# A change to a kernel

A Trainium2 kernel in raw Bass. Each change is traced through the code before it is run; then its result is given, and at the end why.

## The inputs

From the reference program:

~~~python
D_MODEL = 1024
BATCH = 1
SEQ = 256
DEPTH = 2
HEAD_DIM = 64
N_HEADS = D_MODEL // HEAD_DIM
D_FF = 4 * D_MODEL
DECAY_LORA = 64
AAA_LORA = 64
GATE_LORA = 160
N_SHIFT_MIX = 6
BLOCK_Q = 128
N_A_LAYERS = DEPTH // 2
N_B_LAYERS = DEPTH - N_A_LAYERS
NORM_EPS = 1e-6
GN_EPS = 64e-5
N_MIXERS = 2
NEG = -1e30
D_FF_2 = 4 * D_MODEL
RET_HEADS = 4
RET_DK = D_MODEL // RET_HEADS
RET_DV = 2 * RET_DK
RET_CHUNK = 128
RET_THETA = 10000.0
RET_IN = 2 * RET_HEADS * RET_DK + 2 * RET_HEADS * RET_DV
MOBA_HEADS = 8
MOBA_DH = D_MODEL // MOBA_HEADS
MOBA_BLOCK = 256
MOBA_TOPK = 3
MOBA_QCHUNK = 8
ROPE_THETA = 500000.0
ROPE_DIM = MOBA_DH // 4
MOBA_IN = 3 * MOBA_HEADS * MOBA_DH
_drawn_inputs = setup_inputs
def setup_inputs(seed=0):
    out = dict(first_inputs(seed))
    for name, value in second_inputs(seed + 1).items():
        if name != "x":
            out[name + "_2"] = value
    return out
def setup_inputs(seed=0):
    import zlib
    import numpy as np
    out = dict(_drawn_inputs(seed))
    spreads = {}
    factors = {'rwkv_w1': 8.0,
     'rwkv_w2': 8.0,
     'rwkv_a0': 2.977,
     'rwkv_a1': 3.052,
     'rwkv_a2': 3.171,
     'rwkv_k_k': 4.025,
     'rwkv_lnx_w': 2.787,
     'rwkv_lnx_b': 5.155,
     'kv_norm_g': 2.99,
     'k_norm_g': 5.84,
     'attn_norm_g': 5.918,
     'q_norm_g': 6.089,
     'ln_mlp_post_1_2': 2.787,
     'ln_mix_post_1_2': 2.904}
    for name, (base, spread) in spreads.items():
        noise = np.random.default_rng([zlib.crc32(name.encode()), seed]).standard_normal(out[name].shape)
        drawn = base * np.exp(spread * noise) if base else spread * noise
        out[name] = __import__('jax').numpy.asarray(drawn.astype(out[name].dtype))
    for name, factor in factors.items():
        out[name] = (out[name] * factor).astype(out[name].dtype)
    return out
~~~

## The kernel

This version passes the check below. Parts that the changes do not touch are left out, as marked.

~~~python
from contextlib import ExitStack
import numpy as np
import concourse.bass as bass
from concourse import mybir
F32 = mybir.dt.float32
F32R = mybir.dt.float32r
ACT = mybir.ActivationFunctionType
ALU = mybir.AluOpType
AXX = mybir.AxisListType.X
P = 128
D = 1024
T = 256
FF = 4096
MT = T // P
KT = D // P
RAW_RING, SPLIT_RING = 4, 2
# ... lines 17 to 22 stand in the diff
ROPE = 32
NORM_EPS, GN_EPS = 1e-6, 64e-5
NEG = -1e30
GEMMS = [("k", 8, 2), ("v", 8, 2), ("r", 8, 2), ("rwo", 8, 2), ("mlp0", 0, 0),
# ... lines 27 to 29 left out
READER = {"r": "act", "k": "act", "v": "act", "rwo": "sum", "fk": "act", "fv": "act", "fq": "act",
# ... lines 31 to 50 left out
U0, CHUNK0, READ_COUNT, UNITS = plan()
# ... lines 52 to 55 left out
TURNS = [("rwkv", "rwkv_norm_g", 8, True, 0), ("rwo", None, 8, False, 0), ("mlp0", "mlp_norm_g0", 8, True, 0),
# ... lines 57 to 74 left out
FEEDS = ("rwo", "mlp0", "kv", "attn", "mlp1", "ret", "mlp2", "moba", "mlp3")
def turn_bank(name, b):
    return (6, 7, 4, 5)[b] if name in FEEDS else 4 + b % 4
def constants():
    f = np.float32
    i = np.arange(P)
    c = {"ident": np.eye(P, dtype=f)}
# ... lines 82 to 94 stand in the diff
    c["head_spread"] = (i[:, None] == (32 * (h // 2 % 4) + 2 * (h // 8) + h % 2)[None, :]).astype(f)
    c["head_blocks"] = (i[:, None] // HD == i[None, :] // HD).astype(f)
    c["ones_row"] = np.ones((1, KT * T), f)
    causal = np.where(i[:, None] >= i[None, :], 0.0, NEG).astype(f)
    c["causal"] = np.concatenate([causal, np.zeros((P, P), f), causal], 1)
    h = np.arange(RET_H, dtype=f)
    lg = np.log(1.0 - 2.0 ** (-5.0 - h.astype(np.float64)))
    t = np.arange(T)
# ... lines 103 to 117 left out
CONST_KEEP = ["ident", "pair_masks", "scan_masks", "head_window", "head_blocks", "causal"]
def build(nc, a, out):
    with ExitStack() as ctx:
        def sb(name, shape, dt=F32):
            return ctx.enter_context(nc.sbuf_tensor(name, shape, dt))
        def sem(name):
            return ctx.enter_context(nc.semaphore(name))
# ... lines 125 to 131 left out
        keep = {n: sb(f"c_{n}", list(a[n].shape)) for n in CONST_KEEP if n != "causal"}
        ident = keep["ident"]
# ... lines 134 to 139 left out
        psum = [ctx.enter_context(nc.psum_tensor(f"bank{i}", [P, 512], F32)) for i in range(8)]
        def at(off, *dims):
            n = int(np.prod(dims))
            assert off + n <= NA, (off, dims)
            v = arena[:, off:off + n]
            names = "abcd"[:len(dims)]
            if len(dims) == 1:
                return v
            return v.rearrange(f"p ({' '.join(names)}) -> p {' '.join(names)}", **dict(zip(names, dims)))
# ... lines 149 to 160 left out
        bonus = small[:, 32:64]
# ... lines 162 to 177 left out
        E1, E2 = at(8240, KT * 2, LW), at(0, KT * 2, LW)
        kkT, sqT, rn = at(10496, KT, T), at(12544, KT, T), at(22784, T)
# ... lines 180 to 186 stand in the diff
        KB = at(9264, 4, P)
        KKSQ = at(14592, KT, T)
# ... lines 189 to 191 left out
        BONUS = raw[:, 2].rearrange("p k (a t) -> p (k a) t", a=2)
# ... lines 193 to 218 left out
        raw_landed = [sem(f"raw_landed{i}") for i in range(RAW_RING)]
        hi_done, lo_done, unit_used = sem("hi_done"), sem("lo_done"), sem("unit_used")
        acc_read = {"act": sem("acc_read_act"), "dve": sem("acc_read_dve")}
        spread_in = sem("spread_in")
        x_in = [sem(f"x_in{i}") for i in range(4)]
        ident_in, const_in, vecs_in, lora_in = sem("ident_in"), sem("const_in"), sem("vecs_in"), sem("lora_in")
        lnrow_in, fox_in, ret_in, moba_in = sem("lnrow_in"), sem("fox_in"), sem("ret_in"), sem("moba_in")
        post_in, out_done = sem("post_in"), sem("out_done")
        ss_done, ms_done, sd_done, rstd_done, xn_ready = (sem(n) for n in (
            "ss_done", "ms_done", "sd_done", "rstd_done", "xn_ready"))
        xn_act = sem("xn_act")
        turned, turned_hi, turned_lo, hT_ready = sem("turned"), sem("turned_hi"), sem("turned_lo"), sem("hT_ready")
        residual, eps_ready = sem("residual"), sem("eps_ready")
        row_ready, half_done = sem("row_ready"), sem("half_done")
        pss_done, pms_done, psd_done, ptmp_done = (sem(n) for n in (
            "pss_done", "pms_done", "psd_done", "ptmp_done"))
        up_done, up_low, up_sum, square_done, h_hi, h_lo = (sem(n) for n in (
            "up_done", "up_low", "up_sum", "square_done", "h_hi", "h_lo"))
        dve_step, pool_step = sem("dve_step"), sem("pool_step")
        first_mixed, first_hi, first_lo, mixed, mix_hi, mix_lo, lora1, lora1_act, lora2, lora2_read = (sem(n) for n in (
            "first_mixed", "first_hi", "first_lo", "mixed", "mix_hi", "mix_lo", "lora1", "lora1_act", "lora2", "lora2_read"))
        lw_ready, centred, exps_ready, sq_ready, sums_ready, sums_ms, sums_sd, rn_ready, rn_spread, spread_read = (
            sem(n) for n in ("lw_ready", "centred", "exps_ready", "sq_ready", "sums_ready", "sums_ms", "sums_sd",
                             "rn_ready", "rn_spread", "spread_read"))
        bonus_prod, bonus_sum, bonus_read, prepared, rho_ready, scale_ready = (sem(n) for n in (
            "bonus_prod", "bonus_sum", "bonus_read", "prepared", "rho_ready", "scale_ready"))
# ... lines 245 to 253 stand in the diff
                "keys_turned", "keys_ready", "state_prod", "state_ready"))
        kappa_ready, cleared = sem("kappa_ready"), sem("cleared")
        y_centred, y_squared, gn_ms, gn_sd, y_done, gate_ready = (sem(n) for n in (
            "y_centred", "y_squared", "gn_ms", "gn_sd", "y_done", "gate_ready"))
        wf_hi, wf_lo, f_prod, f_z, f_abs, f_ln, negc_ready, zeroed, bias_in = (sem(n) for n in (
            "wf_hi", "wf_lo", "f_prod", "f_z", "f_abs", "f_ln", "negc_ready", "zeroed", "bias_in"))
        logits, masked, maxed, expd, e_turned, pt_ready, av_prod, att_out = (sem(n) for n in (
            "logits", "masked", "maxed", "expd", "e_turned", "pt_ready", "av_prod", "att_out"))
        rope_swapped, rope_cos, roped = sem("rope_swapped"), sem("rope_cos"), sem("roped")
        rotated, scores, decayed, ret_prod, ret_ss, ret_ms, ret_sd, ret_out = (sem(n) for n in (
            "rotated", "scores", "decayed", "ret_prod", "ret_ss", "ret_ms", "ret_sd", "ret_out"))
        block = ctx.enter_context(nc.Block())
# ... lines 266 to 268 left out
        def _(sp):
# ... lines 270 to 278 left out
            sp.dma_start(ident[:, :], a["ident"]).then_inc(ident_in, 16)
# ... lines 280 to 285 left out
            for n in CONST_KEEP[1:-1]:
                sp.dma_start(keep[n][:, :], a[n]).then_inc(const_in, 16)
# ... lines 288 to 307 left out
        def _(act):
            done = [0]
            def hi_unit(u):
# ... lines 311 to 313 left out
                act.activation(whi[:, u % SPLIT_RING], raw[:, u % RAW_RING], ACT.Copy).then_inc(hi_done, 1)
# ... lines 315 to 331 left out
            def norm_first():
# ... lines 333 to 336 left out
                for f in range(2):
                    s = slice(f * UN, (f + 1) * UN)
                    act.activation(XN[:, 1, s], X[:, 1, s], ACT.Copy, scale=norm_rstd[:, 1:2]).then_inc(xn_act, 1)
            def fetch(func):
                act.activation(small[:, 0:1], eps_col, func)
            def turn_hi(name, banks=None):
                i = TI[name]
                _, g, kt, _, half = TURNS[i]
# ... lines 345 to 371 left out
            def by_token(dst, func=ACT.Copy):
                return lambda n, j, b: act.activation(dst[:, j, n * UN:(n + 1) * UN], b[:, :], func,
                                                      scale=norm_rstd[:, j:j + 1])
# ... lines 375 to 433 left out
            def attention(a0, heads, L, E, PT, name):
                for h in range(heads + 1):
                    if h < heads:
# ... lines 437 to 439 left out
                        for m in range(MT):
                            c0, c1 = (0, P) if m == 0 else (P, 3 * P)
# ... lines 442 to 447 left out
                    if h >= 1:
# ... lines 449 to 452 left out
                        act.activation(PT[:, g % 2], psum[2 + g % 2][:, 0:384], ACT.Copy).then_inc(pt_ready, 1)
# ... lines 454 to 463 left out
            for b in range(4):
# ... lines 465 to 467 left out
                act.activation(XH[:, 2 * b:2 * b + 2], XM[0][:, 2 * b:2 * b + 2], ACT.Copy).then_inc(first_hi, 1)
            def mix_to_hi(order, half):
                act.wait_ge(mixed, order)
                act.activation(XH[:, half * KT:(half + 1) * KT], XM[order % 2], ACT.Copy).then_inc(mix_hi, 1)
# ... lines 472 to 479 left out
            act.activation(ta[0:LORA, :], psum[5][0:LORA, 0:T], ACT.Copy).then_inc(lora1_act, 1)
# ... lines 481 to 485 left out
            for q, (dst, bias) in enumerate(((sT, "w0"), (aT, "a0"))):
# ... lines 487 to 492 left out
                if q == 0:
                    act.wait_ge(lora2_read, 4)
                    act.wait_ge(mix_lo, 2)
                    act.activation(lwT, sT, ACT.Copy, scale=-float(np.exp(-0.5))).then_inc(lw_ready, 1)
# ... lines 497 to 499 left out
            act.activation(E2, Lx, ACT.Exp, scale=-1.0).then_inc(exps_ready, 1)
# ... lines 501 to 504 left out
            for b in range(4):
                act.wait_ge(lora2, 8 + b + 1)
                act.activation(G[:, b // 2, (b % 2) * UN:(b % 2 + 1) * UN], psum[4 + b][:, :], ACT.Copy)\
# ... lines 508 to 512 left out
            def corner(c):
                for f in range(2):
# ... lines 515 to 520 stand in the diff
            def group_norm(r):
                act.wait_ge(y_centred, r + 1)
                act.activation(YQ, Y[:, r // 2, (r % 2) * UN:(r % 2 + 1) * UN], ACT.Square).then_inc(y_squared, 1)
                act.wait_ge(gn_ms, r + 1)
                act.activation(gn_var, gn_var, ACT.Sqrt).then_inc(gn_sd, 1)
# ... lines 526 to 545 stand in the diff
                    act.activation(SR[g % 2], psum[4][:, 0:256], ACT.Copy, scale=-1.0).then_inc(rhs_ready, 1)
                    if c == 0:
                        act.wait_ge(keys_turned, g + 1)
                        act.activation(KB, psum[6][:, :].rearrange("p (h s) -> p h s", h=4), ACT.Copy)\
                            .then_inc(keys_ready, 1)
                    act.wait_ge(sa_prod, G_ + 1)
                    act.activation(SA[g % 2], psum[4][:, 256:512], ACT.Copy).then_inc(sa_ready, 1)
                    if c and g == 3:
# ... lines 554 to 559 stand in the diff
            hi_upto(U0["rwo"] + 4 + 1)
            turn_hi("mlp0", (0, 1))
            hi_upto(U0["rwo"] + 4 + 2)
# ... lines 563 to 587 left out
            act.activation(WFH, wf.rearrange("p k n -> p (k n)"), ACT.Copy).then_inc(wf_hi, 1)
# ... lines 589 to 593 left out
            act.activation(fl[0:NH, :], fl[0:NH, :], ACT.Exp, scale=-1.0).then_inc(f_abs, 1)
            act.wait_ge(f_abs, 2)
            act.activation(fl[0:NH, :], fl[0:NH, :], ACT.Ln, bias=1.0).then_inc(f_ln, 1)
# ... lines 597 to 663 left out
        def _(dve):
            done = [0]
            steps = [0]
            def step(ins):
                steps[0] += 1
                ins.then_inc(dve_step, 1)
                dve.wait_ge(dve_step, steps[0])
# ... lines 671 to 674 left out
            def lo_upto(n):
                while done[0] < min(n, UNITS):
                    lo_unit(done[0])
                    done[0] += 1
# ... lines 679 to 704 left out
            def turn_lo(name, banks=None):
                i = TI[name]
                _, g, kt, _, half = TURNS[i]
# ... lines 708 to 815 left out
            def attention(a0, heads, scale, L, CAUSAL, dh, O, name):
                per = 512 // (MT * dh)
                for h in range(heads + 4):
                    if h < heads:
# ... lines 820 to 822 left out
                        dve.scalar_tensor_tensor(L[:, h % 2], psum[h % 2][:, 0:384], scale, CAUSAL,
                                                 ALU.mult, ALU.add).then_inc(masked, 1)
                        dve.wait_ge(masked, a0 + h + 1)
                        for m in range(MT):
                            c0, c1 = (0, P) if m == 0 else (P, 3 * P)
# ... lines 828 to 848 left out
            def mix_to_lo(j, order, half):
                dve.wait_ge(mix_hi, j)
                s = slice(half * KT, (half + 1) * KT)
                dve.tensor_tensor(XL[:, s], XM[order % 2], XH[:, s].bitcast(F32), ALU.subtract).then_inc(mix_lo, 1)
            def first_to_lo(b):
                dve.wait_ge(first_hi, b + 1)
                s = slice(2 * b, 2 * b + 2)
                dve.tensor_tensor(XL[:, s], XM[0][:, s], XH[:, s].bitcast(F32), ALU.subtract).then_inc(first_lo, 1)
# ... lines 857 to 895 left out
            dve.tensor_tensor(Lx, Lx, mids.broadcast_to((P, 2 * KT, LW)), ALU.subtract).then_inc(centred, 1)
# ... lines 897 to 908 left out
            dve.scalar_tensor_tensor(kT, sqT, 1.0, kT, ALU.add, ALU.mult).then_inc(prepared, 1)
# ... lines 910 to 920 left out
            b16 = BE.rearrange("p k (c t) -> p (k c) t", c=2)
            step(dve.tensor_tensor(aT, kkT, aT, ALU.mult))
            dve.tensor_tensor(b16, b16, E2[:, :, 1:LW], ALU.mult).then_inc(prepared, 1)
# ... lines 924 to 955 stand in the diff
                    dve.wait_ge(y_prod, G_ - 1)
                if c == 0 and g < 2:
                    dve.wait_ge(cleared, g + 1)
                for h in range(4):
                    dve.wait_ge(pair_prod, 4 * G_ + h + 1)
                    b = psum[h][:, 0:3 * P].rearrange("p (b t) -> p b t", b=3)
                    for rows, ts in ((slice(0, HD), slice(0, HD)), (slice(0, P), slice(HD, P))):
                        ins = dve.tensor_tensor(M2[g % 2][rows, h, :, ts], b[rows, :, ts], pm[rows, :, ts], ALU.mult)
                    ins.then_inc(pair_masked, 1)
            def state(g):
                dve.wait_ge(state_prod, g + 1)
                for pp in range(2):
                    p = 2 * g + pp
                    dve.scalar_tensor_tensor(S0[:, p], psum[7][:, pp * P:(pp + 1) * P], state_scale[:, p:p + 1],
                                             keep["head_blocks"][:, :], ALU.mult, ALU.mult).then_inc(state_ready, 1)
            def group_norm(r, part):
                y2 = Y[:, r // 2, (r % 2) * UN:(r % 2 + 1) * UN]
                y = y2.rearrange("p (h d) -> p h d", h=8)
                if part == 0:
                    dve.wait_ge(y_ready, 2 * r + 2)
                    step(dve.tensor_reduce(gn_mean, y, AXX, ALU.add))
                    step(dve.tensor_scalar(gn_mean, gn_mean, 1.0 / HD, None, ALU.mult))
                elif part == 1:
                    dve.tensor_tensor(y, y, gn_mean.unsqueeze(2).broadcast_to((P, 8, HD)), ALU.subtract)\
                        .then_inc(y_centred, 1)
                elif part == 2:
                    dve.wait_ge(y_squared, r + 1)
                    step(dve.tensor_reduce(gn_var, YQ.rearrange("p (h d) -> p h d", h=8), AXX, ALU.add))
                    dve.tensor_scalar(gn_var, gn_var, 1.0 / HD, GN_EPS, ALU.mult, ALU.add).then_inc(gn_ms, 1)
                elif part == 3:
                    dve.wait_ge(gn_sd, r + 1)
                    step(dve.reciprocal(gn_var, gn_var))
                    step(dve.tensor_tensor(y, y, gn_var.unsqueeze(2).broadcast_to((P, 8, HD)), ALU.mult))
                elif part == 4:
                    dve.wait_ge(gate_ready, r + 1)
                    step(dve.tensor_tensor(y2, y2, G[:, r // 2, (r % 2) * UN:(r % 2 + 1) * UN], ALU.mult))
                else:
                    dve.tensor_tensor(y2, y2, V[:, r // 2, (r % 2) * UN:(r % 2 + 1) * UN], ALU.add)\
                        .then_inc(y_done, 1)
            def first_work(i):
                if i < 2:
                    dve.wait_ge(acc_read["act"], READ_COUNT[CHUNK0["r"] + i][1])
                    q = slice(i * KT, (i + 1) * KT)
                    dve.tensor_tensor(AR[:, q, 1], r16[:, q], E1[:, q, 1:LW], ALU.mult).then_inc(rho_ready, 1)
                elif i == 2:
                    dve.wait_ge(rho_ready, 2)
                    dve.wait_ge(kappa_ready, 1)
                    dve.wait_ge(lo_done, U0["rwo"])
                    for p in range(KT):
                        ins = dve.scalar_tensor_tensor(BONUS[:, p].rearrange("p (c t) -> p c t", c=2),
# ... lines 1006 to 1030 stand in the diff
                group_norm(3, part)
            turn_lo("rwo", (0, 1))
            for part in range(3, 6):
                group_norm(3, part)
            turn_lo("rwo", (2, 3))
            residual_chunks("rwo", "mlp0")
# ... lines 1037 to 1047 left out
            dve.tensor_tensor(WFL, wf.rearrange("p k n -> p (k n)"), WFH.bitcast(F32), ALU.subtract).then_inc(wf_lo, 1)
# ... lines 1049 to 1065 left out
            dve.tensor_scalar(fz[0:NH, :], fz[0:NH, :], fbias[0:NH, :], None, ALU.add).then_inc(f_z, 1)
# ... lines 1067 to 1082 left out
            dve.tensor_scalar(negc[0:NH, :], fc[0:NH, :], -8.0, None, ALU.mult).then_inc(negc_ready, 1)
# ... lines 1084 to 1097 left out
            for i, (name, dst) in enumerate((("rq", rQ), ("rk", rK))):
                for n in range(2):
# ... lines 1100 to 1103 left out
                    for j in range(2):
# ... lines 1105 to 1111 left out
                        dve.tensor_tensor(dst[:, h, 1], rB[s][:, 0], rA[s][:, 1], ALU.add).then_inc(rotated, 1)
# ... lines 1113 to 1123 left out
            def head_norm(h):
                dve.wait_ge(ret_ss, 2 * h + 2)
                s = ret_sums[:, 2 * h:2 * h + 2]
                dve.tensor_scalar(s, s, 1.0 / RET_DV, NORM_EPS, ALU.mult, ALU.add).then_inc(ret_ms, 1)
# ... lines 1128 to 1169 left out
            def rope(i, name, src, b):
# ... lines 1171 to 1178 left out
                dve.tensor_tensor(x, mTMP[0:ROPE], mTMP2[0:ROPE], ALU.add).then_inc(roped, 1)
# ... lines 1180 to 1197 left out
        @block.gpsimd
        def _(pool):
            pool.wait_ge(const_in, 16 * (len(CONST_KEEP) - 2))
            pool.wait_ge(lora2, 12)
            pool.dma_start(SPREAD.rearrange("p k f -> p (k f)"), a["head_spread"]).then_inc(spread_in, 16)
            pool.wait_ge(prepared, 2)
# ... lines 1204 to 1216 stand in the diff
                v, gt = V[:, c, cols], G[:, c, cols]
                v3 = v.rearrange("p (h d) -> p h d", h=8)
                bs = bonus[:, c * NH + (r % 2) * 8:c * NH + (r % 2) * 8 + 8]
# ... lines 1220 to 1222 left out
                pool.tensor_tensor(v3, v3, bs.unsqueeze(2).broadcast_to((P, 8, HD)), ALU.mult).then_inc(pool_step, 1)
                pool.wait_ge(pool_step, n + 1)
                pool.tensor_tensor(v, v, LNROW[:, 1, cols], ALU.add).then_inc(pool_step, 1)
# ... lines 1226 to 1228 left out
                pool.tensor_tensor(gt, gt, LNROW[:, 0, cols], ALU.mult).then_inc(gate_ready, 1)
            first_turn(0)
            pool.wait_ge(rho_ready, 2)
            pool.memset(M2[0][HD:P, :, :, 0:HD].rearrange("p h b t -> p (h b) t"), 0.0).then_inc(cleared, 1)
# ... lines 1233 to 1239 stand in the diff
            for r in range(4):
# ... lines 1241 to 1243 left out
            pool.dma_start(fbias[0:NH, :], a["f_bias"]).then_inc(fox_in, 16)
# ... lines 1245 to 1268 left out
        def _(pe):
# ... lines 1270 to 1356 left out
            def mlp(i, after):
                b, name, t0 = U0[f"mlp{i}"], f"mlp{i}", 4 * MLP_STEPS * i
                def up(u, j, kg):
                    pe.wait_ge(lo_done, u + 1)
                    for f in range(UK):
                        t = 4 * j + f
                        bank = psum[up_bank(t)]
# ... lines 1364 to 1415 left out
            def head_spread(i, r):
                pe.wait_ge(rn_ready, i + 1)
                pe.wait_ge(spread_in, 16 if i == 0 else 32)
                for p in range(KT):
                    q, j = p // 4, p % 4
                    rows = slice(32 * j, 32 * j + 32)
# ... lines 1422 to 1425 left out
            def attention(a0, heads, dh, q_of, k_of, E, PT, V_, name, O):
                per = 512 // (MT * dh)
                def head_logits(h):
                    if h >= 2:
                        pe.wait_ge(masked, a0 + h - 1)
                    for m in range(MT):
                        c0, n = (0, P) if m == 0 else (P, T)
# ... lines 1433 to 1518 left out
            def half_tiles(c, f, blk):
                rows, ts = slice(f * HD, (f + 1) * HD), slice(c * P + blk * HD, c * P + (blk + 1) * HD)
                return rows, ts, slice(blk * HD, (blk + 1) * HD)
            def prepare(c):
# ... lines 1523 to 1526 left out
                else:
                    pe.wait_ge(sa_ready, 4)
                    pe.wait_ge(y_ready, 4)
                    pe.wait_ge(keys_ready, 4)
                    pe.wait_ge(state_ready, 8)
# ... lines 1532 to 1545 stand in the diff
                        ins = pe.matmul(psum[f][0:HD, p * HD:(p + 1) * HD], BE[rows, p, ts], AR[rows, 2 * p + c, 0, HD:P],
                                        start=(p == 0), stop=(p == KT - 1))
# ... lines 1548 to 1560 stand in the diff
                    pe.wait_ge(pair_masked, 4 * G_)
                for pp in range(2):
                    p = 2 * g + pp
                    for s, src in enumerate((kT, BE)):
                        for f in range(2):
                            rows = slice(f * HD, (f + 1) * HD)
# ... lines 1567 to 1570 left out
                            else:
                                pe.matmul(b[:, 2 * P:3 * P], w, AR[rows, 2 * p + c, 1], start=False, stop=True)\
                                    .then_inc(pair_prod, 1)
            def carried(c, g, bank, which):
                for pp in range(2):
                    p = 2 * g + pp
                    pe.matmul(psum[bank][:, pp * P:(pp + 1) * P], AR[:, 2 * p + c, which], S0[:, p],
                              start=(pp == 0), stop=False)
# ... lines 1579 to 1587 stand in the diff
                            pe.wait_ge(corner_ready, 2 * c + f + 1)
                            if c == 0 and f == 0:
# ... lines 1590 to 1630 stand in the diff
                    pe.wait_ge(pair_masked, 4 * G_ + 4)
                    if G_:
# ... lines 1633 to 1671 left out
                        ins = pe.matmul(psum[5][:, h * HD:(h + 1) * HD], M2[g % 2][:, h, 2],
                                        SA[g % 2][:, h * HD:(h + 1) * HD], start=False, stop=(h == 3))
# ... lines 1674 to 1679 stand in the diff
                            o = psum[7][:, pp * P:(pp + 1) * P]
                            pe.matmul(o, KB[:, pp], SA[g % 2][:, pp * P:(pp + 1) * P], start=(pp == 0), stop=False)
# ... lines 1682 to 1685 left out
            turn("rwo", Y, (0, 1))
# ... lines 1687 to 1705 left out
            for k in range(KT):
                cols = slice(k * NH, (k + 1) * NH)
                pe.matmul(psum[5][0:NH, :], WFH[:, cols], XHL[:, k].rearrange("p h t -> p (h t)"), start=(k == 0), stop=False)
                pe.matmul(psum[5][0:NH, 0:T], WFL[:, cols], XH[:, k], start=False, stop=(k == KT - 1))
            spread_row(norm_rstd, 6, 0, NH).then_inc(f_prod, 1)
# ... lines 1711 to 1803 left out
def laid_out(i):
# ... lines 1805 to 1814 left out
    rows = {"lnx_w": f["rwkv_lnx_w"][0], "lnx_b": f["rwkv_lnx_b"][0]}
# ... lines 1816 to 1822 left out
    cols = np.arange(D).reshape(RET_H, P, 2).transpose(0, 2, 1).reshape(-1)
# ... lines 1824 to 1846 left out
~~~

## The check

Each version is built for the chip and then run in the instruction-level simulator with its race detector on. The run must end, and the outputs must be finite and agree with the reference within bounds. A version can fail by a data race, a semaphore race, a deadlock, NaN or inf, wrong values, a read of memory that it has not written, or a refusal by the build. The simulator fills memory that was never written with NaN and refuses most reads of bytes that still belong to an earlier tile. The race detector takes semaphore waits and drains, with what follows from them, as order. Queue order serves between TensorE's matmuls and transposes, except in the row-tile case below; on another engine it does not order a compute instruction's write after an earlier compute instruction's read, whatever the distance. It also counts as data races, when nothing orders them, two engines on one PSUM bank and 32-partition quadrant, reads included; two matmuls from different row tiles of one tiling mode into one bank and quadrant; and two Pool instructions in which different Q7 cores both read or both write the same 16 partitions, the cores being counted from each operand's start partition. A wait on an engine's compute instruction covers its earlier compute instructions. Most reads of SBUF or PSUM bytes last written under another tensor's name are refused, padding included.

## Change 1, to the kernel above

~~~diff
--- before.py
+++ after.py
@@ -17,6 +17,7 @@
 UK, UN = 4, 512
 NH = 16
 HD = 64
+SB = 32
 LORA, GATE = 64, 160
 RET_H, RET_DV = 4, 512
 MOBA_H, MOBA_D = 8, 128
@@ -82,13 +83,14 @@
     strict = (i[:, None] < i[None, :]).astype(f)
     incl = (i[:, None] <= i[None, :]).astype(f)
     c["pair_masks"] = np.concatenate([strict, incl, incl], 1)
-    j = np.arange(HD)
+    j = np.arange(SB)
     lm = []
-    for m in (1, 2, 4, 8, 16, 32):
+    for m in (1, 2, 4, 8, 16):
         b = j // m
         lm.append(((b[:, None] % 2 == 1) & (b[None, :] == b[:, None] - 1)).astype(f))
-    half = [strict[0:HD, 0:HD], -lm[0].T, -lm[0], np.eye(HD, dtype=f)] + lm[1:]
-    c["scan_masks"] = np.tile(np.concatenate(half, 1), (2, 1))
+    block = [strict[0:SB, 0:SB], -lm[0].T, -lm[0], np.eye(SB, dtype=f)] + lm[1:]
+    place = (np.arange(HD)[None, :] == (i % HD)[:, None]).astype(f)
+    c["scan_masks"] = np.concatenate([np.tile(np.concatenate(block, 1), (4, 1)), place], 1)
     c["head_window"] = np.zeros((P, 142), f)
     c["head_window"][i, 14 + i // HD] = 1.0
     h = np.arange(D) // HD
@@ -180,7 +182,13 @@
         AR = at(4128, KT * 2, 2, P)
         BE = aT
         Y = at(0, MT, D)
-        MB, X2, TI_, TT_ = (at(10496 + 1024 * i, 2, KT, HD) for i in range(4))
+        TI_, X2, T32, TT_ = (at(10496 + 1024 * i, 2, KT, HD) for i in range(4))
+        T32 = T32.rearrange("p f k s -> p f (k s)").rearrange("p f (w k s) -> p f w k s", w=2, s=SB)
+        TI32, TT32 = T32[:, :, 0], T32[:, :, 1]
+        A32 = TI_.rearrange("p f k s -> p f (k s)").rearrange("p f (w k s) -> p f w k s", w=2, s=SB)
+        MB, CA = A32[:, :, 0], A32[:, :, 1]
+        H32 = TT_.rearrange("p f k s -> p f (k s)").rearrange("p f (w k s) -> p f w k s", w=2, s=SB)
+        PM32, HN = H32[:, :, 0], H32[:, :, 1]
         PM = [at(1024, 2, KT, HD), at(8240, 2, KT, HD)]
         M2 = [at(14592, 4, 3, P), raw[:, 2].rearrange("p k n -> p (k n)")[:, UN:4 * UN].rearrange(
             "p (h b t) -> p h b t", h=4, b=3)]
@@ -245,9 +253,12 @@
         pair_prod, pair_masked, half_prod, half_masked, inv_prod, inv_doubled, step_prod, doubled = (sem(n) for n in (
             "pair_prod", "pair_masked", "half_prod", "half_masked", "inv_prod", "inv_doubled", "step_prod", "doubled"))
         beta_prod, beta_ready, turn_prod, ti_ready, tt_half, tt_ready, corner_prod, corner_ready, p1_prod, p1_ready, \
-            t12_prod, t12_ready, t22_ready = (sem(n) for n in (
+            t12_prod, t12_ready, t22_ready, ca_ready, hn_prod, hn_ready, ti64_prod, ti64_ready, tt64_prod, \
+            tt64_ready, bonus_copied, bonus_turned, placed = (sem(n) for n in (
                 "beta_prod", "beta_ready", "turn_prod", "ti_ready", "tt_half", "tt_ready", "corner_prod",
-                "corner_ready", "p1_prod", "p1_ready", "t12_prod", "t12_ready", "t22_ready"))
+                "corner_ready", "p1_prod", "p1_ready", "t12_prod", "t12_ready", "t22_ready", "ca_ready",
+                "hn_prod", "hn_ready", "ti64_prod", "ti64_ready", "tt64_prod", "tt64_ready", "bonus_copied",
+                "bonus_turned", "placed"))
         rhs_prod, rhs_ready, sa_prod, sa_ready, y_prod, y_ready, keys_turned, keys_ready, state_prod, \
             state_ready = (sem(n) for n in (
                 "rhs_prod", "rhs_ready", "sa_prod", "sa_ready", "y_prod", "y_ready",
@@ -515,6 +526,10 @@
                     act.wait_ge(corner_prod, 2 * c + f + 1)
                     act.activation(X2[0:HD, f], psum[f][0:HD, :].rearrange("p (h s) -> p h s", h=KT), ACT.Copy)\
                         .then_inc(corner_ready, 1)
+                for f in range(2):
+                    act.wait_ge(beta_ready, 2 * c + f + 1)
+                    act.activation(CA[:, f], psum[4 + f][:, 256:512].rearrange("p (h s) -> p h s", h=KT), ACT.Copy)\
+                        .then_inc(ca_ready, 1)
             corner(0)
             read_chunk("r", 1, by_feature(rT))
             hi_upto(U0["rwo"] + 2)
@@ -526,20 +541,33 @@
             for c in range(2):
                 if c == 0:
                     act.wait_ge(bonus_sum, 1)
-                    act.activation(bonus, psum[7][:, 0:32], ACT.Copy).then_inc(bonus_read, 1)
+                    act.activation(rn, psum[7][:, 0:T], ACT.Copy).then_inc(bonus_copied, 1)
                 else:
                     corner(1)
-                    group_norm(0)
                     group_norm(1)
+                for f in range(2):
+                    act.wait_ge(hn_prod, 2 * c + f + 1)
+                    act.activation(HN[:, f], psum[f][:, 0:256].rearrange("p (h s) -> p h s", h=KT), ACT.Copy, scale=-1.0)\
+                        .then_inc(hn_ready, 1)
+                for f in range(2):
+                    act.wait_ge(ti64_prod, 2 * c + f + 1)
+                    act.activation(TI_[0:HD, f], psum[2 + f][0:HD, :].rearrange("p (h s) -> p h s", h=KT), ACT.Copy)\
+                        .then_inc(ti64_ready, 1)
                 for f in range(2):
                     act.wait_ge(p1_prod, 2 * c + f + 1)
                     act.activation(X2[HD:P, f], psum[f][HD:P, :].rearrange("p (h s) -> p h s", h=KT), ACT.Copy)\
                         .then_inc(p1_ready, 1)
                 for f in range(2):
                     act.wait_ge(t12_prod, 2 * c + f + 1)
-                    act.activation(PM[c][HD:P, f], TT_[HD:P, f], ACT.Copy).then_inc(t22_ready, 1)
                     act.activation(PM[c][0:HD, f], psum[2 + f][0:HD, :].rearrange("p (h s) -> p h s", h=KT),
                                    ACT.Copy, scale=-1.0).then_inc(t12_ready, 1)
+                if c == 0:
+                    act.wait_ge(bonus_turned, 1)
+                    for q in range(2):
+                        act.activation(
+                            bonus[:, q * NH:(q + 1) * NH].rearrange("p (b j f) -> p j b f", b=2, j=4),
+                            psum[7][:, T + q * P:T + (q + 1) * P].rearrange("p (j w) -> p j w", j=4)[:, :, 0:4]
+                            .rearrange("p j (b f) -> p j b f", b=2), ACT.Copy).then_inc(bonus_read, 1)
                 for g in range(4):
                     G_ = 4 * c + g
                     act.wait_ge(rhs_prod, G_ + 1)
@@ -554,6 +582,8 @@
                         group_norm(2)
                     act.wait_ge(y_prod, G_ + 1)
                     act.activation(Y[:, c, g * 256:(g + 1) * 256], psum[5][:, 0:256], ACT.Copy).then_inc(y_ready, 1)
+                if c == 0:
+                    group_norm(0)
             turn_hi("rwo", (0, 1))
             group_norm(3)
             turn_hi("rwo", (2, 3))
@@ -924,32 +954,38 @@
             dve.tensor_tensor(AR[:, :, 0], kk16, E1[:, :, 0:P], ALU.mult).then_inc(prepared, 1)
             dve.wait_ge(scale_ready, 1)
             dve.wait_ge(const_in, 16 * (len(CONST_KEEP) - 2))
-            masks = keep["scan_masks"][:, :].rearrange("p (i s) -> p i s", s=HD)
+            masks = keep["scan_masks"][:, 0:8 * SB].rearrange("p (i s) -> p i s", s=SB)
             pm = keep["pair_masks"][:, :].rearrange("p (b t) -> p b t", b=3)
             def eight(i):
-                return masks[:, i:i + 1].broadcast_to((P, KT, HD))
+                return masks[:, i:i + 1].broadcast_to((P, KT, SB))
             def bank8(b):
-                return psum[b][:, :].rearrange("p (h s) -> p h s", h=KT)
+                return psum[b][:, 0:KT * SB].rearrange("p (h s) -> p h s", h=KT)
             def prepare(c):
                 for f in range(2):
                     dve.wait_ge(beta_prod, 2 * c + f + 1)
                     dve.tensor_tensor(MB[:, f], bank8(4 + f), eight(0), ALU.mult).then_inc(beta_ready, 1)
                 for f in range(2):
                     dve.wait_ge(turn_prod, 2 * c + f + 1)
-                    step(dve.tensor_tensor(TI_[:, f], bank8(6 + f), eight(2), ALU.mult))
-                    dve.tensor_tensor(TI_[:, f], TI_[:, f], eight(3), ALU.add).then_inc(ti_ready, 1)
+                    step(dve.tensor_tensor(TI32[:, f], bank8(6 + f), eight(2), ALU.mult))
+                    dve.tensor_tensor(TI32[:, f], TI32[:, f], eight(3), ALU.add).then_inc(ti_ready, 1)
             def level(c, i, work):
                 for f in range(2):
-                    n = 10 * c + 2 * i + f
+                    n = 8 * c + 2 * i + f
                     dve.wait_ge(half_prod, n + 1)
-                    dve.tensor_tensor(PM[c][:, f], bank8(f), eight(4 + i), ALU.mult).then_inc(half_masked, 1)
+                    dve.tensor_tensor(PM32[:, f], bank8(f), eight(4 + i), ALU.mult).then_inc(half_masked, 1)
+                for f in range(2):
+                    n = 8 * c + 2 * i + f
+                    dve.wait_ge(inv_prod, n + 1)
+                    dve.tensor_tensor(TI32[:, f], TI32[:, f], bank8(2 + f), ALU.subtract).then_inc(inv_doubled, 1)
+                    dve.wait_ge(step_prod, n + 1)
+                    dve.tensor_tensor(TT32[:, f], TT32[:, f], bank8(4 + f), ALU.subtract).then_inc(doubled, 1)
                 work(i)
+            def last_level(c):
                 for f in range(2):
-                    n = 10 * c + 2 * i + f
-                    dve.wait_ge(inv_prod, n + 1)
-                    dve.tensor_tensor(TI_[:, f], TI_[:, f], bank8(2 + f), ALU.subtract).then_inc(inv_doubled, 1)
-                    dve.wait_ge(step_prod, n + 1)
-                    dve.tensor_tensor(TT_[:, f], TT_[:, f], bank8(4 + f), ALU.subtract).then_inc(doubled, 1)
+                    b = psum[4 + f][:, :].rearrange("p (h s) -> p h s", h=KT)
+                    dve.wait_ge(tt64_prod, 2 * c + f + 1)
+                    dve.tensor_copy(TT_[:, f], b).then_inc(tt64_ready, 1)
+                    dve.tensor_copy(PM[c][HD:P, f], b[HD:P]).then_inc(t22_ready, 1)
             def pair_mask(c, g):
                 G_ = 4 * c + g
                 if G_ >= 2:
@@ -1006,25 +1042,29 @@
                                                        AR[:, 2 * p:2 * p + 2, 1], gain("r_k", p),
                                                        k16[:, 2 * p:2 * p + 2], ALU.mult, ALU.mult)
                     ins.then_inc(bonus_prod, 1)
-                elif i == 3:
-                    lo_upto(U0["rwo"] + 2)
             def norm_work(i):
-                for r, part in ([(0, 0), (0, 1)], [(0, 2), (0, 3), (0, 4)], [(0, 5), (1, 0), (1, 1)],
-                                [(1, 2), (1, 3)], [(1, 4), (1, 5)])[i]:
+                for r, part in ([(0, 3), (0, 4)], [(0, 5), (1, 0), (1, 1)], [(1, 2), (1, 3)], [(1, 4), (1, 5)])[i]:
                     group_norm(r, part)
             prepare(0)
             dve.wait_ge(kappa_ready, 1)
             for c in range(2):
                 if c:
                     prepare(1)
-                for i in range(5):
+                for i in range(4):
                     level(c, i, norm_work if c else first_work)
+                last_level(c)
                 for g in range(4):
                     pair_mask(c, g)
                     if c == 0 and g:
                         state(g - 1)
+                        if g < 3:
+                            lo_upto(U0["rwo"] + g)
+                        else:
+                            group_norm(0, 0)
+                            group_norm(0, 1)
                 if c == 0:
                     state(3)
+                    group_norm(0, 2)
             for part in range(6):
                 group_norm(2, part)
             for part in range(3):
@@ -1204,13 +1244,13 @@
             pool.wait_ge(exps_ready, 2)
             pool.tensor_tensor(k16, k16, E2[:, :, 1:LW], ALU.mult).then_inc(kappa_ready, 1)
             def first_turn(c):
-                masks = keep["scan_masks"][:, :].rearrange("p (i s) -> p i s", s=HD)
+                masks = keep["scan_masks"][:, 0:8 * SB].rearrange("p (i s) -> p i s", s=SB)
                 for f in range(2):
                     pool.wait_ge(beta_ready, 2 * c + f + 1)
-                    pool.tensor_tensor(TT_[:, f], MB[:, f], masks[:, 1:2].broadcast_to((P, KT, HD)), ALU.mult)\
+                    pool.tensor_tensor(TT32[:, f], MB[:, f], masks[:, 1:2].broadcast_to((P, KT, SB)), ALU.mult)\
                         .then_inc(tt_half, 1)
                     pool.wait_ge(tt_half, 2 * c + f + 1)
-                    pool.tensor_tensor(TT_[:, f], TT_[:, f], masks[:, 3:4].broadcast_to((P, KT, HD)), ALU.add)\
+                    pool.tensor_tensor(TT32[:, f], TT32[:, f], masks[:, 3:4].broadcast_to((P, KT, SB)), ALU.add)\
                         .then_inc(tt_ready, 1)
             def gate(r):
                 c, cols, n = r // 2, slice((r % 2) * UN, (r % 2 + 1) * UN), 3 * r
@@ -1233,7 +1273,7 @@
             pool.wait_ge(lo_done, U0["rwo"])
             for i in range(2):
                 pool.dma_start(LNROW[:, i], a[ROWS[i]].partition_broadcast(P)).then_inc(lnrow_in, 16)
-            pool.wait_ge(bonus_read, 1)
+            pool.wait_ge(bonus_read, 2)
             pool.memset(M2[1][HD:P, :, :, 0:HD].rearrange("p h b t -> p (h b) t"), 0.0).then_inc(cleared, 1)
             first_turn(1)
             pool.wait_ge(lnrow_in, 32)
@@ -1532,14 +1572,21 @@
                     pe.wait_ge(pair_masked, 16)
                 for turned_ in range(2):
                     for p in range(KT):
-                        for f, blk in ((0, 0), (1, 1), (0, 1), (1, 0)):
-                            rows, ts, cols = half_tiles(c, f, blk)
-                            o = psum[4 + 2 * turned_ + f][cols, p * HD:(p + 1) * HD]
-                            be, kap = BE[rows, p, ts], AR[rows, 2 * p + c, 0, cols]
-                            ins = pe.matmul(o, kap if turned_ else be, be if turned_ else kap, start=(p == 0),
-                                            stop=(p == KT - 1))
-                            if p == KT - 1 and (f, blk) in ((0, 1), (1, 0)):
-                                ins.then_inc(turn_prod if turned_ else beta_prod, 1)
+                        for b in range(4):
+                            for f in range(2):
+                                rows, cols = slice(f * HD, (f + 1) * HD), slice(b * SB, (b + 1) * SB)
+                                ts = slice(c * P + b * SB, c * P + (b + 1) * SB)
+                                o = psum[4 + 2 * turned_ + f][cols, :].rearrange("p (w k s) -> p k w s", w=2, s=SB)[:, p]
+                                be, kap = BE[rows, p, ts], AR[rows, 2 * p + c, 0, cols]
+                                if turned_:
+                                    ins = pe.matmul(o[:, 0], kap, be, start=(p == 0), stop=(p == KT - 1))
+                                elif b % 2:
+                                    ins = pe.matmul(o[:, 0], be, kap, start=(p == 0), stop=(p == KT - 1))
+                                else:
+                                    kap = AR[rows, 2 * p + c, 0, b * SB:(b + 2) * SB].rearrange("p (w s) -> p w s", w=2)
+                                    ins = pe.matmul(o, be, kap, start=(p == 0), stop=(p == KT - 1))
+                                if p == KT - 1 and b == 3:
+                                    ins.then_inc(turn_prod if turned_ else beta_prod, 1)
                 for p in range(KT):
                     for f in range(2):
                         rows, ts, _ = half_tiles(c, f, 0)
@@ -1548,13 +1595,68 @@
                         if p == KT - 1:
                             ins.then_inc(corner_prod, 1)
             chunk("r", 1, "feature", 0, mid=(4, lambda: prepare(0)))
-            def both(bank, w, x, f):
+            def four(bank, w, x, f):
                 for p in range(KT):
-                    for blk in range(2):
-                        rows = slice(blk * HD, (blk + 1) * HD)
-                        ins = pe.matmul(psum[bank][rows, p * HD:(p + 1) * HD], w[rows, f, p], x[rows, f, p],
+                    for b in range(4):
+                        rows = slice(b * SB, (b + 1) * SB)
+                        ins = pe.matmul(psum[bank][rows, p * SB:(p + 1) * SB], w[rows, f, p], x[rows, f, p],
                                         start=(p == 0), stop=(p == KT - 1))
                 return ins
+            place = keep["scan_masks"][:, 8 * SB:8 * SB + HD]
+            def last_level(c):
+                for f in range(2):
+                    pe.wait_ge(inv_doubled, 8 * c + 6 + f + 1)
+                    for p in range(KT):
+                        for b in (0, 2):
+                            rows, out_ = slice(b * SB, (b + 1) * SB), slice((b + 1) * SB, (b + 2) * SB)
+                            ins = pe.matmul(psum[f][out_, p * SB:(p + 1) * SB], CA[rows, f, p], TI32[rows, f, p],
+                                            start=(p == 0), stop=(p == KT - 1))
+                    ins.then_inc(hn_prod, 1)
+                for f in range(2):
+                    pe.wait_ge(doubled, 8 * c + 6 + f + 1)
+                    for p in range(KT):
+                        for b in range(4):
+                            rows, cols = slice(b * SB, (b + 1) * SB), slice(p * HD, (p + 1) * HD)
+                            pe.matmul(psum[4 + f][rows, cols], TI32[rows, f, p], place[rows, :], start=(p == 0),
+                                      stop=(p == KT - 1 and b % 2 == 1))
+                        for b in range(2):
+                            rows, cols = slice(b * SB, (b + 1) * SB), slice(p * HD, (p + 1) * HD)
+                            ins = pe.matmul(psum[2 + f][rows, cols], TT32[rows, f, p], place[rows, :], start=(p == 0),
+                                            stop=(p == KT - 1 and b == 0))
+                    ins.then_inc(placed, 1)
+                for f in range(2):
+                    pe.wait_ge(hn_ready, 2 * c + f + 1)
+                    pe.wait_ge(placed, 2 * c + f + 1)
+                    for p in range(KT):
+                        c0 = p * HD
+                        ins = pe.matmul(psum[2 + f][SB:HD, c0:c0 + SB], TT32[SB:HD, f, p], HN[SB:HD, f, p], start=False,
+                                        stop=(p == KT - 1))
+                    ins.then_inc(ti64_prod, 1)
+                    for p in range(KT):
+                        c0 = p * HD + SB
+                        for b in (1, 3):
+                            rows, out_ = slice(b * SB, (b + 1) * SB), slice((b - 1) * SB, b * SB)
+                            ins = pe.matmul(psum[4 + f][out_, c0:c0 + SB], HN[rows, f, p], TT32[rows, f, p], start=False,
+                                            stop=(p == KT - 1))
+                    ins.then_inc(tt64_prod, 1)
+                for f in range(2):
+                    pe.wait_ge(ti64_ready, 2 * c + f + 1)
+                    for p in range(KT):
+                        ins = pe.matmul(psum[f][HD:P, p * HD:(p + 1) * HD], X2[0:HD, f, p], TI_[0:HD, f, p],
+                                        start=(p == 0), stop=(p == KT - 1))
+                    ins.then_inc(p1_prod, 1)
+                if c == 0:
+                    pe.wait_ge(bonus_copied, 1)
+                    for q in range(2):
+                        ins = pe.transpose(psum[7][:, T + q * P:T + (q + 1) * P], rn[:, q * P:(q + 1) * P], ident[:, :])
+                    ins.then_inc(bonus_turned, 1)
+                for f in range(2):
+                    pe.wait_ge(tt64_ready, 2 * c + f + 1)
+                    pe.wait_ge(p1_ready, 2 * c + f + 1)
+                    for p in range(KT):
+                        ins = pe.matmul(psum[2 + f][0:HD, p * HD:(p + 1) * HD], X2[HD:P, f, p], TT_[HD:P, f, p],
+                                        start=(p == 0), stop=(p == KT - 1))
+                    ins.then_inc(t12_prod, 1)
             def pair_products(c, g):
                 G_ = 4 * c + g
                 if g:
@@ -1579,9 +1681,9 @@
             for c in range(2):
                 if c:
                     prepare(1)
-                for i in range(5):
+                for i in range(4):
                     for f in range(2):
-                        n = 10 * c + 2 * i + f
+                        n = 8 * c + 2 * i + f
                         if i == 0:
                             pe.wait_ge(ti_ready, 2 * c + f + 1)
                             pe.wait_ge(tt_ready, 2 * c + f + 1)
@@ -1590,41 +1692,29 @@
                                 pe.wait_ge(acc_read["act"], READ_COUNT[CHUNK0["r"] + 1][1])
                         else:
                             pe.wait_ge(inv_doubled, n - 1)
-                        both(f, MB, TI_, f).then_inc(half_prod, 1)
-                    if c == 0 and i == 4:
-                        pe.wait_ge(bonus_prod, 1)
-                        for q in range(2 * KT):
-                            cq, p = q // KT, q % KT
-                            ins = pe.matmul(psum[7][:, 16 * cq + 2 * p:16 * cq + 2 * p + 2],
-                                            BONUS[:, p, cq * P:(cq + 1) * P], keep["head_window"][:, 14:16],
-                                            start=(q == 0), stop=(q == 2 * KT - 1))
-                        ins.then_inc(bonus_sum, 1)
+                        four(f, MB, TI32, f).then_inc(half_prod, 1)
                     for f in range(2):
-                        n = 10 * c + 2 * i + f
+                        n = 8 * c + 2 * i + f
                         pe.wait_ge(half_masked, n + 1)
                         if i:
                             pe.wait_ge(doubled, n - 1)
-                        both(2 + f, TT_, PM[c], f).then_inc(inv_prod, 1)
-                        both(4 + f, PM[c], TT_, f).then_inc(step_prod, 1)
-                for f in range(2):
-                    pe.wait_ge(inv_doubled, 10 * c + 8 + f + 1)
+                        else:
+                            pe.wait_ge(ca_ready, 2 * c + f + 1)
+                        four(2 + f, TT32, PM32, f).then_inc(inv_prod, 1)
+                        four(4 + f, PM32, TT32, f).then_inc(step_prod, 1)
+                if c == 0:
+                    pe.wait_ge(bonus_prod, 1)
                     for p in range(KT):
-                        ins = pe.matmul(psum[f][HD:P, p * HD:(p + 1) * HD], X2[0:HD, f, p], TI_[0:HD, f, p],
-                                        start=(p == 0), stop=(p == KT - 1))
-                    ins.then_inc(p1_prod, 1)
-                for f in range(2):
-                    pe.wait_ge(doubled, 10 * c + 8 + f + 1)
-                    pe.wait_ge(p1_ready, 2 * c + f + 1)
-                    for p in range(KT):
-                        ins = pe.matmul(psum[2 + f][0:HD, p * HD:(p + 1) * HD], X2[HD:P, f, p], TT_[HD:P, f, p],
-                                        start=(p == 0), stop=(p == KT - 1))
-                    ins.then_inc(t12_prod, 1)
+                        q, j = p // 4, p % 4
+                        ins = pe.matmul(psum[7][SB * j:SB * j + SB, 0:T], keep["head_window"][:, 14 - 2 * q:46 - 2 * q],
+                                        BONUS[:, p], start=(q == 0), stop=(q == 1))
+                    ins.then_inc(bonus_sum, 1)
+                last_level(c)
                 pe.wait_ge(t12_ready, 2 * c + 2)
                 pe.wait_ge(t22_ready, 2 * c + 2)
                 if c == 0:
                     pe.wait_ge(kappa_ready, 1)
                     pe.wait_ge(rho_ready, 2)
-                    pe.wait_ge(bonus_read, 1)
                 pair_products(c, 0)
                 for g in range(4):
                     G_ = 4 * c + g
@@ -1674,6 +1764,7 @@
                     ins.then_inc(y_prod, 1)
                     if c == 0:
                         pe.wait_ge(keys_ready, g + 1)
+                        pe.wait_ge(bonus_read, 2)
                         if g:
                             pe.wait_ge(state_ready, 2 * g)
                         for pp in range(2):
~~~

### Trace

1. The diff in order.
 - `SB = 32`. `scan_masks` becomes 8 masks of 32 columns plus a 64-column `place`.
 - Arena names: `TI_` at 10496 (halves `MB`, `CA`), `X2` at 11520, `T32` at 12544 (`TI32`, `TT32`), `TT_` at 13568 (`PM32`, `HN`).
 - Thirteen new semaphores.
 - ACT: copies to `CA`, `HN`, `TI_` and `rn`, a two-part `bonus` read, `group_norm(0)` moved to the end of c=0.
 - DVE: 4 levels instead of 5, a `last_level` with two copies, `lo_upto` and norm parts moved.
 - Pool: 32-wide `first_turn`, `bonus_read` awaited at 2.
 - PE: 32-wide products in banks 4 to 7, `four`, `last_level`, a new bonus sum and transpose in bank 7, `bonus_read` awaited before the state products.

2. Constants. Masks: strict, -lm0.T, -lm0, eye, then m=2,4,8,16, so 8 of 32 columns; `eight(4 + i)` for i=0..3 uses 4..7. `np.tile(..., (4, 1))` gives 128 rows, and `place` is [128, 64], so the tensor is 320 wide, and the old one was 576. Space shrinks. The printed semaphores come to roughly 156 with the new ones, under the 256 on the core, of which some are reserved. Both close.

3. Beta products. For p=0, b=0, f=0: `be` is [64,32], `kap` [64,2,32], and `o` covers columns 0..31 and 256..287 of bank 4, quadrant 0. Could odd b leave columns 256..511 unwritten where ACT copies all 128 partitions into `CA`? The gate copy `act.activation(G..., psum[4 + b][:, :]` shows banks 4 and 5 held full data earlier, so the bytes are old but finite, and `last_level` reads `CA[rows...]` only for b in (0, 2). `start=(p == 0)` clears the quadrant's bits once. Later p find clear bits and overwrite. Row half f always goes to its own bank, so row tiles never meet.

4. Is `CA` read against another engine? ACT waits `beta_ready` 2c+f+1 after DVE has read the bank. PE overwrites bank 4+f in level 0 only after `ca_ready` 2c+f+1. Closed. ACT reaches `corner(0)` before reading chunk r,1, as the diff's order prints, so PE's wait is fed.

5. Levels. n runs 8c+2i+f: c=0 gives 0..7, c=1 gives 8..15. At i=1,f=0, n=2, the wait is `inv_doubled` 1, the increment of level 0,f=0; at c=1,i=3,f=1, n=15 waits 14. `four` maps row block b to output quadrant b. `PM32` is overwritten after `half_prod` n+1, which PE completes after the previous `step_prod`, so its readers are finished. Work moved behind the updates changes no count.

6. Last level, algebra. `MB` is A transposed, `CA` holds A21 transposed. `CA.T @ TI32` is A21·T11 in quadrant b+1, and HN its negative. `TT32.T @ HN` is -T22·A21·T11, at rows 32..63 and columns c0..c0+31: T21. `HN.T @ TT32` is T21 transposed, at quadrant b-1, column p*64+32. `TT32.T @ place` places T, `TI32.T @ place` places T transposed, block b in column half b%2. The zero half from `place` sets the bits, so the later `start=False` product adds onto zero. Values agree with the former 64-wide inverse.

7. Row tiles. Does tile 1 write quadrant 0 of bank 4+f just after tile 0 placed there? PE waits `placed` 2c+f+1, and that increment sits after every placement of f, so completion orders them. The hn product puts tile 0 in quadrant 1 of bank f, where tile 1 wrote half products; `inv_doubled` follows DVE's wait on `half_prod`, also ordered. For T21, placement b=1 and product both use tile 1. The Trainium skill puts the tile positions at 0/32/64/96, which covers block 3.

8. Overlays. ACT writes `TI_[0:HD, f]` over `MB` and `CA` of f after `ti64_prod`; all PE readers precede it. Pool's `MB` read precedes `tt_ready`. DVE writes `TT_[:, f]` over `PM32` and `HN` of f after `tt64_prod`, whose matmuls were the last readers. `PM[0]` overlaps E2; DVE has waited `kappa_ready` before the loop, and ACT's half follows `t12_prod`, itself after `tt64_ready`. In c=1, `MB` is rewritten after `beta_prod`, behind all c=0 readers.

9. Banks. p1 writes bank f after `ti64_ready`, and ACT's earlier HN copies are complete by then. t12 writes bank 2+f after `p1_ready`, following ACT's `TI_` copies. DVE reads bank 4+f twice; PE's next use waits `t22_ready` 2c+2. No two engines meet.

10. Bonus. p=5: q=1, j=1, window 12..43, so rows 32+2 and 32+3 of bank 7 receive heads 10 and 11. After the transpose the column is 32j+2b+f, and ACT stores it at head 8b+2j+f = 10 for b=1, j=1, f=0. Right. All 128 rows of bank 7 are written, columns 0..255; ACT copies to `rn`, and PE transposes after `bonus_copied`. Bank 7 is next written by the state products after `bonus_read` 2. Pool clears M2[1] over BONUS only after `bonus_read` 2. What else occupies 22784..23039 is in left-out lines.

11. Deadlock. PE issues the bonus sum before `last_level`; ACT copies it, then HN, `TI_`, p1, t12, then waits `bonus_turned`, which PE made before t12. DVE's g=1 mask waits `cleared` 2, fed by Pool after `bonus_read`. No cycle.

12. Group norm 0. DVE does parts 0 and 1 after `state(2)`: `y_ready` 2 is reached by g=1. ACT squares after g=3, DVE part 2 waits `y_squared` 1, then c=1 runs part 3 on `gn_sd` 1. Part 4 waits `gate_ready` 1, which Pool reaches after `first_turn(1)`, fed by `prepare(1)`. ACT's `group_norm(1)` waits `y_centred` 2, made in level 1's work, and PE needs ACT only at hn afterwards. The squares now come while the last c=0 state product may still read `KB`; the line placing `YQ` is left out. `lo_upto` to +1, +2 reaches the old total.

13. Weighing: every printed count, overlay and bank closes. The riskiest new access is the tile-1 product into quadrant 0 of bank 4+f; `pe.wait_ge(placed, 2 * c + f + 1)` closes it. Unseen placements of `YQ` and whatever shares `rn` leave some doubt. The forecast is a pass.

Verdict before the run: it passes the check (chance of passing: 77 in 100).

### Result

The version passed the check. It also gave the right result on a Trainium2 chip.

## Why change 1 passed

A near version failed with a data race:

~~~text
PsumBankConflict: PSUM bank conflict (core 0): Activation READ(bank4) and the earlier DVE READ(bank4) both use PSUM bank 4, partitions 0-31, and nothing orders them: the earlier instruction is DVE instruction #130 and engine Activation is only synchronized with DVE instructions through #129.
Prior Instruction I-2706 : DVE TensorTensor wait:S[beta_prod]>=1 out=[dt.float32@arena_set+10496:[[24320, 128], [1, 256]]] in=[dt.float32@bank4_set:[[512, 128], [1, 256]], dt.float32@c_scan_masks_set:[[320, 128], [0, 8], [1, 32]]] op=AluOpType.mult  update:S[beta_ready]++1
[cut]
~~~

From that version to this one:

~~~diff
--- before.py
+++ after.py
@@ -255,9 +255,9 @@
         beta_prod, beta_ready, turn_prod, ti_ready, tt_half, tt_ready, corner_prod, corner_ready, p1_prod, p1_ready, \
             t12_prod, t12_ready, t22_ready, ca_ready, hn_prod, hn_ready, ti64_prod, ti64_ready, tt64_prod, \
-            tt64_ready, bonus_copied, bonus_turned = (sem(n) for n in (
+            tt64_ready, bonus_copied, bonus_turned, placed = (sem(n) for n in (
                 "beta_prod", "beta_ready", "turn_prod", "ti_ready", "tt_half", "tt_ready", "corner_prod",
                 "corner_ready", "p1_prod", "p1_ready", "t12_prod", "t12_ready", "t22_ready", "ca_ready",
                 "hn_prod", "hn_ready", "ti64_prod", "ti64_ready", "tt64_prod", "tt64_ready", "bonus_copied",
-                "bonus_turned"))
+                "bonus_turned", "placed"))
         rhs_prod, rhs_ready, sa_prod, sa_ready, y_prod, y_ready, keys_turned, keys_ready, state_prod, \
             state_ready = (sem(n) for n in (
@@ -528,5 +528,5 @@
                         .then_inc(corner_ready, 1)
                 for f in range(2):
-                    act.wait_ge(beta_prod, 2 * c + f + 1)
+                    act.wait_ge(beta_ready, 2 * c + f + 1)
                     act.activation(CA[:, f], psum[4 + f][:, 256:512].rearrange("p (h s) -> p h s", h=KT), ACT.Copy)\
                         .then_inc(ca_ready, 1)
@@ -1607,5 +1607,4 @@
                 for f in range(2):
                     pe.wait_ge(inv_doubled, 8 * c + 6 + f + 1)
-                    pe.wait_ge(ca_ready, 2 * c + f + 1)
                     for p in range(KT):
                         for b in (0, 2):
@@ -1623,8 +1622,10 @@
                         for b in range(2):
                             rows, cols = slice(b * SB, (b + 1) * SB), slice(p * HD, (p + 1) * HD)
-                            pe.matmul(psum[2 + f][rows, cols], TT32[rows, f, p], place[rows, :], start=(p == 0),
-                                      stop=(p == KT - 1 and b == 0))
+                            ins = pe.matmul(psum[2 + f][rows, cols], TT32[rows, f, p], place[rows, :], start=(p == 0),
+                                            stop=(p == KT - 1 and b == 0))
+                    ins.then_inc(placed, 1)
                 for f in range(2):
                     pe.wait_ge(hn_ready, 2 * c + f + 1)
+                    pe.wait_ge(placed, 2 * c + f + 1)
                     for p in range(KT):
                         c0 = p * HD
@@ -1698,4 +1699,6 @@
                         if i:
                             pe.wait_ge(doubled, n - 1)
+                        else:
+                            pe.wait_ge(ca_ready, 2 * c + f + 1)
                         four(2 + f, TT32, PM32, f).then_inc(inv_prod, 1)
                         four(4 + f, PM32, TT32, f).then_inc(step_prod, 1)
~~~

The tightest place is bank 4+f after the beta products. DVE reads columns 0 to 255 for `MB` and ACT reads columns 256 to 511 for `CA`: different columns, same bank and quadrants. The message shows that the checker counts two reads there as a conflict. In the near version ACT waited only for `beta_prod`, the same event as DVE's multiply, so nothing ordered ACT's read of bank4 after DVE instruction #130. Here ACT runs `act.wait_ge(beta_ready, 2 * c + f + 1)`, and that multiply's own `.then_inc(beta_ready, 1)` supplies the count.

The other side is PE's first overwrite of the bank, `four(4 + f, PM32, TT32, f)` at level 0, held by `pe.wait_ge(ca_ready, 2 * c + f + 1)`. The near version waited for `ca_ready` only in `last_level`, after the levels had written the bank; a failure from that is likely but not run.

The cross-row-tile writes into bank 4+f in `last_level` are ordered by `placed`, which the near version lacked; that fault is also not run, since its run stopped at the ACT and DVE pair. The bank-and-quadrant rule comes from the message and the Trainium skill's PSUM page, which lists read against read as a collision on the chip and also forbids two row tiles of one tiling mode to write one bank and quadrant at the same time.

The trace in hindsight. The forecast was right. Step 4 decided it: ACT waits for `beta_ready`, PE for `ca_ready`. Step 7 closes the row tiles of bank 4+f with `placed`.
Step 8's "ACT's half follows `t12_prod`, itself after `tt64_ready`" holds only per f, which is enough.
Step 12's "`y_ready` 2 is reached by g=1" holds by count: part 0 with r=0 waits for 2, and ACT increments once per g.
Step 3's account of the odd blocks that these products leave unwritten is sound: `CA` is read for b 0 and 2 only.
Step 1 miscounts: the diff adds ten semaphores, `ca_ready` to `placed`, not thirteen. Step 2's rough total of 156 is therefore about 153, so the forecast is not touched.
Steps 10 and 12 left `rn`'s neighbours and `YQ`'s place open on left-out lines; the pass settles both for the check.

To carry over. When a change gives a second engine a read of a PSUM bank and quadrant that another engine already reads after the same producer, check that one of the two reads is ordered after the other's own completion, not only after the producer's, and that the next writer of the bank is ordered after both reads.
